# A change to a kernel

A Trainium2 kernel in Tile. Each change is traced through the code before it is run; then its result is given, and at the end why.

## The inputs

From the reference program:

~~~python
D_MODEL = 1024
BATCH = 1
SEQ = 1024
DEPTH = 1
CHUNK = 64
N_META = 16
EPS = 1e-6
ATT_HEADS = 8
ATT_KV_HEADS = 2
ATT_HEAD_DIM = 64
WINDOW = 128
WINDOW_CHUNKS = WINDOW // CHUNK
GLA_HEADS = 4
GLA_DK = 64
GLA_DV = 128
GLA_GATE_RANK = 16
GLA_GATE_TEMP = 16.0
D_FF = 2816
ATT_Q = ATT_HEADS * ATT_HEAD_DIM
ATT_KV = ATT_KV_HEADS * ATT_HEAD_DIM
GLA_QK = GLA_HEADS * GLA_DK
GLA_V = GLA_HEADS * GLA_DV
SPLITS = (ATT_Q, ATT_KV, ATT_KV, GLA_QK, GLA_QK, GLA_V, GLA_V, GLA_GATE_RANK, D_MODEL, D_MODEL)
D_IN = ATT_Q + 2 * ATT_KV + 2 * GLA_QK + 2 * GLA_V + GLA_GATE_RANK + 2 * D_MODEL
kernel_name = "hybrid_swa_sink_alibi_gla_macaron_meta"
_drawn_inputs = setup_inputs
def setup_inputs(seed: int = 0) -> dict:
    key = jax.random.key(seed)
    ks = jax.random.split(key, 24)
    f32 = jnp.float32
    def nrm(k, shape, scale):
        return jax.random.normal(k, shape, f32) * scale
    def gain(k, shape):
        return 1.0 + 0.02 * jax.random.normal(k, shape, f32)
    return {
        "x": nrm(ks[0], (BATCH, SEQ, D_MODEL), 1.0),
        "meta_tokens": nrm(ks[1], (N_META, D_MODEL), 1.0),
        "ffn1_norm": gain(ks[2], (DEPTH, D_MODEL)),
        "ffn1_w_gate": nrm(ks[3], (DEPTH, D_MODEL, D_FF), D_MODEL ** -0.5),
        "ffn1_w_up": nrm(ks[4], (DEPTH, D_MODEL, D_FF), D_MODEL ** -0.5),
        "ffn1_w_down": nrm(ks[5], (DEPTH, D_FF, D_MODEL), D_FF ** -0.5),
        "mix_norm": gain(ks[6], (DEPTH, D_MODEL)),
        "w_in": nrm(ks[7], (DEPTH, D_MODEL, D_IN), D_MODEL ** -0.5),
        "gla_gate_w": nrm(ks[8], (DEPTH, GLA_GATE_RANK, GLA_QK), GLA_GATE_RANK ** -0.5),
        "gla_gate_b": nrm(ks[9], (DEPTH, GLA_QK), 0.1),
        "gla_out_norm": gain(ks[10], (DEPTH, GLA_DV)),
        "att_sinks": nrm(ks[11], (DEPTH, ATT_HEADS), 1.0),
        "w_branch_att": nrm(ks[12], (DEPTH, ATT_Q, D_MODEL), ATT_Q ** -0.5),
        "w_branch_gla": nrm(ks[13], (DEPTH, GLA_V, D_MODEL), GLA_V ** -0.5),
        "w_out": nrm(ks[14], (DEPTH, D_MODEL, D_MODEL), D_MODEL ** -0.5),
        "ffn2_norm": gain(ks[15], (DEPTH, D_MODEL)),
        "ffn2_w_gate": nrm(ks[16], (DEPTH, D_MODEL, D_FF), D_MODEL ** -0.5),
        "ffn2_w_up": nrm(ks[17], (DEPTH, D_MODEL, D_FF), D_MODEL ** -0.5),
        "ffn2_w_down": nrm(ks[18], (DEPTH, D_FF, D_MODEL), D_FF ** -0.5),
        "final_norm": gain(ks[19], (D_MODEL,)),
    }
def setup_inputs(seed=0):
    import zlib
    import numpy as np
    out = dict(_drawn_inputs(seed))
    spreads = {}
    factors = {'ffn1_norm': 5.711,
     'mix_norm': 4.098,
     'gla_gate_b': 3.993,
     'gla_out_norm': 8.0,
     'att_sinks': 64.0,
     'ffn2_norm': 20.742,
     'final_norm': 8.045}
    for name, (base, spread) in spreads.items():
        noise = np.random.default_rng([zlib.crc32(name.encode()), seed]).standard_normal(out[name].shape)
        drawn = base * np.exp(spread * noise) if base else spread * noise
        out[name] = __import__('jax').numpy.asarray(drawn.astype(out[name].dtype))
    for name, factor in factors.items():
        out[name] = (out[name] * factor).astype(out[name].dtype)
    return out
~~~

## The kernel

This version passes the check below. Parts that the changes do not touch are left out, as marked.

~~~python
from contextlib import ExitStack
import concourse.bass as bass
import concourse.tile as tile
from concourse import mybir
from concourse.masks import make_identity
from concourse._compat import with_exitstack
F32 = mybir.dt.float32
F32R = mybir.dt.float32r
BF16 = mybir.dt.bfloat16
U32 = mybir.dt.uint32
I32 = mybir.dt.int32
AF = mybir.ActivationFunctionType
ALU = mybir.AluOpType
PSUM = bass.MemoryType.PSUM
P = 128
D = 1024
KT = D // P
S = 1024
NM = 16
T = S + NM
DFF = 2816
NF = DFF // P
# ... lines 23 to 26 left out
C_AQ, C_AK, C_AV, C_GQ, C_GK, C_GV, C_GR, C_GL, C_GA, C_GB = (
# ... lines 28 to 33 left out
):
    nc = tc.nc
    const = ctx.enter_context(tc.tile_pool(name="const", bufs=1))
    tmp = ctx.enter_context(tc.tile_pool(name="tmp", bufs=4))
    sml = ctx.enter_context(tc.tile_pool(name="sml", bufs=4))
    ps_singles = ExitStack()
    psp = ps_singles.enter_context(tc.tile_pool(name="psp", bufs=8, space=PSUM))
    dram = ctx.enter_context(tc.tile_pool(name="dram", bufs=1, space=bass.MemoryType.DRAM))
    w_main = ctx.enter_context(tc.tile_pool(name="wmain", bufs=6))
    r_main = ctx.enter_context(tc.tile_pool(name="rmain", bufs=2))
    def bank(name="ps"):
        return psp.tile([P, 512], F32, tag="ps", name=name)
    TP = 1088
    def atile(name, dt=F32, pool=None, cols=T):
        return (pool or act).tile([P, TP], dt, tag="a", name=name, align_bytes=256)[:, 32:32 + cols]
    TW = 520
    def ttile(name, dt=F32, n=512):
        return tmp.tile([P, TW], dt, tag="t", name=name)[:, 0:n]
# ... lines 52 to 61 left out
    def load_vectors(vs, eng):
        at, n = vs[0][0], sum(v[2] for v in vs)
        vrow = ttile("vrow")[0:32, 0:P]
        for a, v, k in vs:
            eng.dma_start(out=vrow[a - at:a - at + k, :], in_=v.rearrange("o (k p) -> (o k) p", p=P))
        def turn():
            vps = bank("vps")
            nc.tensor.transpose(vps[:, 0:n], vrow[0:n, :], ident[0:n, 0:n])
            nc.scalar.copy(vec[:, at:at + n], vps[:, 0:n])
        return turn
    def mm(ps, wh, wl, xh, xl, between=()):
        n = len(wh)
        for k in range(n):
            if k < len(between):
                between[k]()
            nc.tensor.matmul(ps, wh[k], xh[k], start=(k == 0), stop=False)
            nc.tensor.matmul(ps, wh[k], xl[k], start=False, stop=False)
            nc.tensor.matmul(ps, wl[k], xh[k], start=False, stop=(k == n - 1))
    def split(hi, lo, src):
        nc.scalar.copy(hi, src)
        nc.vector.tensor_sub(lo, src, hi.bitcast(F32))
    class Weights:
        def __init__(self, ws, rs):
            self.ws, self.rs, self.i, self.j = ws, rs, 0, 0
        def raw(self, views, eng=None):
            pool = self.rs[self.j % len(self.rs)]
            self.j += 1
            raw = pool.tile([P, 1024], F32, tag="raw", name="raw")
            for rows, dst, src in views:
                (eng or nc.sync).dma_start(out=dst(raw[rows, :]), in_=src)
            return raw
        def cut(self, raw, cols=1024, eng=None, pinned=False):
            pool = self.ws[self.i % len(self.ws)]
            self.i += 1
            hi = pool.tile([P, 1024], F32R, tag="w", name="whi", align_bytes=128)
            lo = pool.tile([P, 1024], F32R, tag="w", name="wlo", align_bytes=128)
            a = nc.scalar.copy(hi[:, 0:cols], raw[:, 0:cols])
            b = (eng or nc.vector).tensor_sub(lo[:, 0:cols], raw[:, 0:cols], hi[:, 0:cols].bitcast(F32))
            if pinned:
                tc.keep_in_program_order(a)
                tc.keep_in_program_order(b)
            return hi, lo
    ALLROWS = slice(0, P)
    def cols_view(w, c0, m=P, k=KT):
        return [(ALLROWS, lambda r: r[:, 0:k * m].rearrange("p (k m) -> p k m", k=k),
                 w[:, c0:c0 + m].rearrange("(k p) m -> p k m", p=P))]
    def rows_view(w, f):
        return [(ALLROWS, lambda r: r, w[f * P:(f + 1) * P, :])]
    def ktiles(hl, m=P, k=KT):
        return [[t[:, i * m:(i + 1) * m] for i in range(k)] for t in hl]
    PRODUCTS = (("b", "A11", "B11"), ("a", "A12", "B21"), ("b", "S2", "T2"), ("d", "S1", "T1"),
                ("b", "S3", "T3"), ("d", "S4", "B22"), ("b", "A22", "T4"))
    NAMES = [n for _, _, n in PRODUCTS]
    WHERE = ((0, 0), (0, 0), (0, 1), (4, 1), (4, 1), (0, 1), (4, 0))
    WB = 512
    LAST = 2
    NG = (NF - LAST) // 4
    ORDER = [0, NG - 1, *range(1, NG - 1)]
    def raw_tile():
        return r_main.tile([P, 1024], F32, tag="raw", name="raw")
    class Acc:
        def __init__(self, ps, n):
            if n <= 512:
                self.parts, self.all = [(ps[:, 0:n], 0, n)], ps[:, 0:n]
            else:
                k = n // 2
                self.parts = [(ps[:, i * 512:i * 512 + k], i * k, k) for i in range(2)]
                self.all = ps.rearrange("p (s n) -> p s n", s=2)[:, :, 0:k]
    class Seven:
        def __init__(self, name, n, acc, pools, wg, wu, wd, wide=None):
            self.n, self.acc, self.wide = n, acc, wide or n
            self.t_a, self.t_b, self.blk, self.s_pool, self.w_ext = pools
            self.wg, self.wu, self.wd = wg, wu, wd
            self.ring, self.slot = [w_main] * 6 + [self.w_ext] * 2, 0
            if wd is not None:
                self.mid_dram = dram.tile([2 * NG, 7, P, 2 * n], F32, name=f"{name}mid")
                self.last_dram = dram.tile([LAST, 2, P, 2 * n], F32, name=f"{name}last")
            self.tops = {k: [None] * 4 for k in ("B11", "B21", "B12", "B22", "T1", "T2", "T3", "T4")}
            self.pair, self.pending, self.here, self.spare = [], [], {}, None
            self.at = 0
        def block(self, name, dt=F32):
            return self.blk.tile([P, self.wide], dt, tag="h", name=name)[:, 0:self.n]
        def sum_tile(self):
            return self.s_pool.tile([P, WB], F32, tag="s", name="s") if self.s_pool else self.block("s")
        def by_parts(self, x):
            return x if self.n <= 512 else x.rearrange("p (s n) -> p s n", s=2)
        def operand(self, first, name, dt=F32R):
            pool = self.t_a if first else self.t_b
            if self.n % 32:
                return pool.tile([P, 2 * self.n], dt, tag="t", name=name)
            return pool.tile([P, 2 * self.n], dt, tag="t", name=name, align_bytes=128)
        def ring_tile(self, name):
            self.slot += 1
            return self.ring[(self.slot - 1) % len(self.ring)].tile([P, 1024], F32R, tag="w", name=name, align_bytes=128)
        def ext_tile(self):
            return self.w_ext.tile([P, 1024], F32, tag="w", name="raw2", align_bytes=128)
        def plain_raw(self, views, raw=None):
            raw = raw or raw_tile()
            for rows, dst, src in views:
                nc.sync.dma_start(out=dst(raw[rows, :]), in_=src)
            return raw
        def plain_cut(self, raw, eng=None, whole=True):
            hi, lo = self.ring_tile("whi"), self.ring_tile("wlo")
            def cut(at, n):
                nc.scalar.copy(hi[:, at:at + n], raw[:, at:at + n])
                (eng or nc.vector).tensor_sub(lo[:, at:at + n], raw[:, at:at + n], hi[:, at:at + n].bitcast(F32))
            if not whole:
                return (hi, lo), [lambda at=at: cut(at, WB) for at in (0, WB)]
            cut(0, 2 * WB)
            return hi, lo
        def plain_weights(self, views, raw=None):
            return self.plain_cut(self.plain_raw(views, raw))
        def halves(self, x, src, n=None):
            n = n or self.n
            nc.scalar.copy(x[:, 0:n], src)
            nc.vector.tensor_sub(x[:, n:2 * n], src, x[:, 0:n].bitcast(F32))
            return x
        def group(self, a1, a2):
            return Group(self, a1, a2)
        def keep(self, dst, src):
            hi, lo = [self.block(x, F32R) for x in ("kh", "kl")]
            nc.scalar.copy(hi, src)
            nc.vector.tensor_sub(lo, src, hi.bitcast(F32))
            nc.sync.dma_start(out=dst[:, 0:self.n], in_=hi.bitcast(F32))
            nc.sync.dma_start(out=dst[:, self.n:], in_=lo.bitcast(F32))
        def token_sums(self, ub, between):
            b11, b21, b12, b22 = ub[0][0:4], ub[0][4:8], ub[1][0:4], ub[1][4:8]
            for k in range(4):
                nc.vector.tensor_sub(b11[k], b12[k], b11[k])
                nc.vector.tensor_sub(b12[k], b22[k], b12[k])
                nc.vector.tensor_sub(b22[k], b22[k], b11[k])
            def cut(n, k, src):
                self.tops[n][k] = self.halves(self.operand(False, "tt"), src[k])
            for n, bs in (("T2", b22), ("T1", b11)):
                for k in range(4):
                    cut(n, k, bs)
                    between(n, k)
            def fourth(ks):
                for k in ks:
                    nc.vector.tensor_sub(b21[k], b21[k], b22[k])
                    cut("T4", k, b21)
            self.pending += [lambda k=k: cut("T3", k, b12) for k in range(4)] + [lambda k=k: fourth((k, k + 1)) for k in (0, 2)]
        def middle(self, f, m0, m1):
            if f >= NF - LAST:
                for c, x in enumerate((m0, m1)):
                    self.pending.append(lambda c=c, x=x: self.keep(self.last_dram[f - (NF - LAST), c], x))
                return
            self.pair.append((m0, m1))
            if f % 2 == 0:
                return
            (b11, b12), (b21, b22) = self.pair
            self.pair.clear()
            d = self.mid_dram[f // 2]
            t1, t2 = self.block("tm"), self.block("tm")
            def work(n, src, sums=()):
                def go():
                    for x in sums:
                        nc.vector.tensor_sub(*x)
                    if f == NF - LAST - 1:
                        self.here[n] = self.halves(self.down_tile(n), src)
                    else:
                        self.keep(d[NAMES.index(n)], src)
                return go
            self.pending.extend([
                work("B11", b11, [(t1, b12, b11)]), work("B21", b21, [(b12, b22, b12)]),
                work("T2", t2, [(t2, b22, t1)]), work("T1", t1, [(b21, b21, t2)]),
                work("T3", b12), work("B22", b22), work("T4", b21)])
        def pump(self):
            free = not self.pending
            if self.pending:
                self.pending.pop(0)()
            if self.spare:
                self.spare.turn(free and self.at > 0)
            self.at = (self.at + 1) % 7
        def gate_up(self, f):
            raws = []
            for w in (self.wg, self.wu):
                raws.append(raw_tile())
                nc.sync.dma_start(out=raws[-1].rearrange("p (k m) -> p k m", k=KT),
                                  in_=w[:, f * P:(f + 1) * P].rearrange("(k p) m -> p k m", p=P))
            g = Group(self, *raws)
            cols = [k * P for k in range(4)]
            v, pump = self.by_parts, self.pump
            def product(i):
                return g.product(i, g.weights(i), self.tops, cols, 0, f)
            b = product(0)
            g0, u1 = self.block("g0"), self.block("u1")
            nc.scalar.copy(v(g0), b)
            pump()
            a = product(1)
            nc.vector.tensor_add(v(g0), a, v(g0))
            g.sums(nc.vector)
            nc.scalar.activation(g0, g0, AF.Silu)
            pump()
            product(2)
            g1 = self.block("g1")
            nc.scalar.copy(v(g1), b)
            pump()
            d = product(3)
            nc.scalar.copy(v(u1), d)
            pump()
            product(4)
            nc.vector.tensor_add(v(u1), b, v(u1))
            pump()
            product(5)
            nc.vector.tensor_add(v(g1), d, v(g1))
            nc.scalar.activation(g1, g1, AF.Silu)
            pump()
            product(6)
            nc.vector.tensor_mul(v(g0), b, v(g0))
            nc.vector.tensor_mul(u1, u1, g1)
            pump()
            self.middle(f, g0, u1)
        def gate_ups(self, fs):
            for f in fs:
# ... lines 277 to 282 stand in the diff
            return self.operand(n in ("B11", "B21"), "tm")
        def load_t(self, turn, at, eng):
            n, pair = NAMES[at // 2], 2 * ORDER[turn] + at % 2
            if pair < 2 * NG - 1:
                x = self.down_tile(n)
                eng.dma_start(out=x.bitcast(F32), in_=self.mid_dram[pair, NAMES.index(n)])
                self.ts.setdefault((turn, n), []).append(x)
        def load_weights(self, step):
            kg, half = ORDER[step // 2], step % 2
            raws = []
            for r in (0, 4):
                m = 2 * half + r
                raw = raw_tile() if step % 2 else self.ext_tile()
                wv = self.wd[kg * 4 * P:(kg + 1) * 4 * P, m * P:(m + 2) * P].rearrange("(a b p) m -> p b a m", b=2, p=P)
                for b in range(2):
                    nc.sync.dma_start(out=raw[:, b * WB:(b + 1) * WB].rearrange("p (a m) -> p a m", a=2), in_=wv[:, b])
                raws.append(raw)
            return Group(self, *raws)
        def down(self, h_src):
            self.h = [[None] * 2 for _ in range(KT)]
            AHEAD, LATE = 2, 4
            self.ts, old, coming = {}, [(m, c) for m in range(KT) for c in range(2)], []
            group = self.load_weights(0)
            for at in range(14):
                self.load_t(0, at, nc.sync)
                if at == 3:
                    follow = self.load_weights(1)
            group.sums(nc.vector)
            made = [group.weights(i) for i in range(AHEAD)]
            for step in range(2 * NG):
                half = step % 2
                last = step == 2 * NG - 1
                for i, (r, c) in enumerate(WHERE):
                    slot = 7 * step + i
                    if i + AHEAD < 7:
                        made.append(group.weights(i + AHEAD))
                    elif not last:
                        if i + AHEAD == 7:
                            follow.sums(nc.gpsimd)
                        made.append(follow.weights(i + AHEAD - 7))
# ... lines 323 to 329 left out
                    pss = [group.product(i, w, ts, (j * P, 2 * P + j * P), j, step) for j in range(2)]
                    for j in range(2):
                        m = 2 * half + j + r
                        if self.h[m][c] is None:
                            self.h[m][c] = self.block("h2")
# ... lines 335 to 337 left out
                    if slot in (0, 1, 2, 4, 5, 7, 8):
                        self.pump()
                    if step and i in (1, 4):
# ... lines 341 to 343 left out
                        if old and not last:
                            m, c = old.pop(0)
                            x = ttile("old", n=self.n)
                            nc.sync.dma_start(out=x, in_=h_src[c, m])
                            coming.append((m, c, x))
                if not last:
                    group, follow = follow, self.load_weights(step + 2) if step + 2 < 2 * NG else None
        def load_last(self, first):
            mids = []
            for c in range(2):
                for f in range(LAST):
                    x = self.operand(first, "tl")
                    nc.sync.dma_start(out=x.bitcast(F32), in_=self.last_dram[f, c])
                    mids.append(x)
            ws = [self.plain_weights(rows_view(self.wd, NF - LAST + f), self.ext_tile()) for f in range(LAST)]
            return mids, ws
    class Group:
        def __init__(self, ffn, a1, a2):
            self.ffn = ffn
            self.a = {"A11": a1[:, 0:WB], "A12": a1[:, WB:], "A21": a2[:, 0:WB], "A22": a2[:, WB:]}
            self.accs = {}
        def sums(self, eng):
            a = self.a
            for s, x, y, add in (("S1", "A21", "A22", True), ("S2", "S1", "A11", False),
                                 ("S3", "A11", "A21", False), ("S4", "A12", "S2", False)):
                a[s] = self.ffn.sum_tile()
                (eng.tensor_add if add else eng.tensor_sub)(a[s], a[x], a[y])
        def weights(self, i):
            return self.ffn.halves(self.ffn.ring_tile("wop"), self.a[PRODUCTS[i][1]], WB)
        def product(self, i, w, ts, cols, which, turn):
            key = (PRODUCTS[i][0], which)
            first = key not in self.accs
            if first:
                self.accs[key] = Acc(self.ffn.acc(*key, turn), self.ffn.n)
            acc, n = self.accs[key], self.ffn.n
            for k, (x, c) in enumerate(zip(ts[PRODUCTS[i][2]], cols)):
                wh, wl = w[:, c:c + P], w[:, WB + c:WB + c + P]
                xh, xl = x if isinstance(x, tuple) else (x[:, 0:n], x[:, n:])
                for at, (y, z) in enumerate(((wh, xh), (wh, xl), (wl, xh))):
                    for ps, s0, sn in acc.parts:
                        nc.tensor.matmul(ps, y, z[:, s0:s0 + sn], start=(first and k == 0 and at == 0),
                                         stop=(at == 2 and k == len(cols) - 1), skip_group_check=True)
            return acc.all
    N1 = T // 2
    r1, ra, f1 = ExitStack(), ExitStack(), ExitStack()
    blk = r1.enter_context(tc.tile_pool(name="blk1", bufs=17, side="right"))
    t_a = ra.enter_context(tc.tile_pool(name="ta1", bufs=8, side="right"))
    t_b = f1.enter_context(tc.tile_pool(name="tb1", bufs=20))
    w_ext = f1.enter_context(tc.tile_pool(name="wext1", bufs=2))
    shift1 = w_ext.tile([P, 32], F32, name="shift1", bufs=1)
    nc.gpsimd.memset(shift1, 0.0)
    s_pool = f1.enter_context(tc.tile_pool(name="sums1", bufs=4))
# ... lines 396 to 404 left out
    ffn1 = Seven("f1", N1, acc1, (t_a, t_b, blk, s_pool, w_ext), ffn1_w_gate, ffn1_w_up, ffn1_w_down)
    xt = [ffn1.operand(False, f"x{t}", F32)[:, 0:D] for t in range(9)]
    racc = ffn1.operand(False, "racc", F32)
    kept = {(f, c): ffn1.operand(False, "kept") for c in range(2) for f in range(LAST)}
    extra = [ffn1.operand(False, "rawx", F32)[:, 0:1024] for _ in range(2)]
    def load_x(t, eng):
        eng.dma_start(out=xt[t], in_=x[t * P:(t + 1) * P, :])
    xs = sml.tile([P, 9], F32, tag="xs", name="xs", bufs=1)
    rt = sml.tile([P, 9], F32, tag="rt", name="rt", bufs=1)
    nc.scalar.activation(xs[:, 0:1], eps_t, AF.Sqrt)
# ... lines 415 to 418 left out
        for _ in range(n):
# ... lines 420 to 445 left out
    B = [[None] * KT, [None] * KT]
# ... lines 447 to 469 left out
    def first_put(q, m, ps):
# ... lines 471 to 473 left out
        g, cols = vec[:, G1 + m:G1 + m + 1], slice(c0, c0 + n)
        hi, lo = B[0][m][:, cols], B[0][m][:, N1 + c0:N1 + c0 + n]
        nc.scalar.activation(hi, ps, AF.Copy, scale=g)
        nc.vector.scalar_tensor_tensor(lo, ps, g, hi.bitcast(F32), op0=ALU.mult, op1=ALU.subtract)
# ... lines 478 to 485 left out
    def second_put(q, m, ps):
# ... lines 487 to 489 left out
        raw = s_pool.tile([P, WB], F32, tag="s", name="xr")[:, 0:n]
        u, hi = ub[1][m][:, c0:c0 + n], B[1][m][:, c0:c0 + n]
# ... lines 492 to 505 left out
        for lo, k, w, at in ((t0, 2, P, 0),) + (((8, 1, NM, 256),) if q == 1 else ()):
# ... lines 507 to 522 left out
    def head_products(q, ws, hooks, both=False):
        c, c0, n = CH[q]
        pss = [bank(x)[:, 0:n] for x in ("pg", "pu")]
        at = 0
        for i, k in [(i, k) for k in range(KT) for i in range(2)] if both else [(i, k) for i in range(2) for k in range(KT)]:
# ... lines 528 to 530 left out
            wh, wl = [w[:, k * P:(k + 1) * P] for w in ws[i]]
            xh, xl = B[c][k][:, c0:c0 + n], B[c][k][:, N1 + c0:N1 + c0 + n]
# ... lines 533 to 541 left out
    def head_out(f, q, pss=None):
        c, c0, n = CH[q]
        x, a = kept[f, c], ttile("a")[:, 0:n]
        hi, lo = x[:, c0:c0 + n], x[:, N1 + c0:N1 + c0 + n]
# ... lines 546 to 559 left out
    for i in range(2):
        w, parts = ffn1.plain_cut(head_raws[i], None, False)
        heads[0].append(w)
        cuts.append(parts)
    def cut(f, i, eng=None):
        return lambda: heads[f].append(ffn1.plain_cut(head_raws[2 * f + i], eng))
# ... lines 566 to 614 left out
    ffn1.tops.update(B11=B[0][0:4], B21=B[0][4:8], B12=B[1][0:4], B22=B[1][4:8])
    out_c, ends = [None] * 2, []
    def more(f, hooks):
        ws = [ffn1.plain_weights(cols_view(w, f * P)) for w in (ffn1_w_gate, ffn1_w_up)]
# ... lines 619 to 636 left out
    dbl.update(down=False, a=ExitStack(), b=ExitStack())
    dbl["pools"] = [dbl[x].enter_context(tc.tile_pool(name=f"psd{x}", bufs=1, space=PSUM, side=side, reuse_waits="tile"))
# ... lines 639 to 645 left out
    class Lane:
        def __init__(self, tile):
            self.tile, self.job, self.at = tile, None, 0
        def raw(self, n, k):
# ... lines 650 to 659 left out
        def pre(self, src, hi, lo, n, k):
            to = gu_dram[FIRST[k - 4]][n] if k >= 4 else wo_dram[n][k]
            hi, lo = hi.bitcast(F32R), lo.bitcast(F32R)
# ... lines 663 to 672 left out
            t = [self.raw(n, k) for n in ("A21", "A22", "A11")] + [self.tile("ph")]
# ... lines 674 to 718 left out
    mids, ws = ffn1.load_last(True)
# ... lines 720 to 733 left out
    def double(name, at=None):
        turns[0] += 1
        return two_banks((turns[0] - 1) % 4 if at is None else at, name)
    accs = [sums1[:, c * N1:(c + 1) * N1] for c in range(2)]
# ... lines 738 to 744 left out
        for w, lo, hi, d in ((P, 0, 4, dg), (NM // 2, 4, 5, dm)):
# ... lines 746 to 757 left out
    def scaled(m, c):
        u = ub[m][c]
        nc.vector.scalar_tensor_tensor(u, u, vec[:, GM + m:GM + m + 1], accs[c], op0=ALU.mult, op1=ALU.mult)
        for to, at, n in ((c * 512, 0, 512), (S + 8 * c, 512, NM // 2)):
            hi, lo = u_hi[m][:, to:to + n], u_lo[m][:, to:to + n]
# ... lines 763 to 766 left out
    raws = [wt.raw(v) for v in plain_views[0:2]]
# ... lines 768 to 773 left out
    for c in range(2):
# ... lines 775 to 777 left out
        for m in range(KT):
            if (c, m) == (1, 6):
                dbl["a"].close()
                singles.append(ctx.enter_context(tc.tile_pool(name="psa", bufs=4, space=PSUM, side="right")))
            acc = Acc(double("pd", m % 4 if c == 0 else PLACES[m]), N1)
            n = 0
            for f in range(LAST):
                x, w = mids[LAST * c + f], [y[:, m * P:(m + 1) * P] for y in ws[f]]
                for y, c0 in ((w[0], 0), (w[0], N1), (w[1], 0)):
                    for ps, s0, sn in acc.parts:
                        nc.tensor.matmul(ps, y, x[:, c0 + s0:c0 + s0 + sn], start=(n == 0), stop=(n == 3 * LAST - 1),
                                         skip_group_check=True)
# ... lines 790 to 811 left out
    singles.append(ctx.enter_context(tc.tile_pool(name="psb", bufs=4, space=PSUM)))
    def bank(name="ps"):
        bank_turn[0] += 1
        return singles[(bank_turn[0] - 1) // 2 % 2].tile([P, 512], F32, tag="ps", name=name)
# ... lines 816 to 852 left out
    def together(pairs, hooks=()):
        pss = [(i, c0, n, bank("pj")) for i, (c0, n) in pairs]
        for k in range(KT):
            if k in hooks:
                hooks[k]()
            for i, c0, n, ps in pss:
                wh, wl = [w[k] for w in hw[i]]
                xh, xl = u_hi[k][:, c0:c0 + n], u_lo[k][:, c0:c0 + n]
# ... lines 861 to 863 left out
        for i, c0, n, ps in pss:
            plain_evac[i](ps, c0, n)
    GR = 2 * NM
    def low_weights():
        raw = wt.raw(cols_view(w_in, C_GL, NM))
# ... lines 869 to 908 left out
    b11, b21, b12, b22 = [[ub[r + k][c][:, 0:512] for k in range(4)] for r, c in ((0, 0), (4, 0), (0, 1), (4, 1))]
# ... lines 910 to 916 left out
    for n, bs, first in (("T2", b22, True), ("T1", b11, True), ("T3", b12, False)):
# ... lines 918 to 924 left out
    g8.tops.update(B11=[halves_of(k, 0) for k in range(4)], B21=[halves_of(4 + k, 0) for k in range(4)],
                   B22=[halves_of(4 + k, 1) for k in range(4)])
    for k in range(4):
        hi, lo = halves_of(k, 1)
# ... lines 929 to 960 left out
        ps = bank("z")[:, 0:n]
        nc.tensor.matmul(ps, gw[:, p * P:(p + 1) * P], glow[0:3 * GR, c0:c0 + n], start=True, stop=True)
        nc.scalar.activation(e, ps, AF.Abs, bias=bg)
        nc.vector.tensor_scalar(b, ps, bg, 0.0, op0=ALU.add, op1=ALU.min)
# ... lines 965 to 983 left out
        at = lambda i: by(b)[:, :, i:i + 1].to_broadcast([P, n // P, P])
        nc.vector.tensor_tensor(by(d), at(P - 1), by(b), op=ALU.subtract)
        nc.vector.tensor_tensor(by(f), by(b), at(63), op=ALU.subtract)
# ... lines 987 to 1005 left out
    AHEAD, cols = 2, [k * P for k in range(4)]
    g8.ring = [w_main] * 6
    group, follow = gate_weights(0), gate_weights(2)
# ... lines 1009 to 1012 left out
    for m in range(0, 16, 2):
        others = [decay(*x) for x in pieces.pop(0)] if m >= KT else []
        xs = {}
# ... lines 1016 to 1026 left out
        group, follow = follow, gate_weights(m + 4) if m + 4 < 16 else None
# ... lines 1028 to 1030 left out
    wt.ws = [w_main]
    def project_units(views, chunks, evac):
        state = {}
        def unit(c0, n):
            if "w" not in state:
                state["w"] = ktiles(wt.cut(wt.raw(views)))
            wh, wl = state["w"]
# ... lines 1038 to 1043 left out
    qp = right.enter_context(tc.tile_pool(name="qp", bufs=1, side="right", reuse_waits="tile"))
    mix, att = ExitStack(), ExitStack()
    g_pool = mix.enter_context(tc.tile_pool(name="gp", bufs=3))
    ap_ = att.enter_context(tc.tile_pool(name="att", bufs=1, reuse_waits="tile"))
    MB = 18
    KB = P + MB
    W = 3 * 64 + MB
    qs = [qp.tile([P, 16, 256], F32R, tag="qs", name=f"qs{g}", bufs=2, align_bytes=128) for g in range(2)]
    kh = [ap_.tile([P, 8 * KB], F32R, name=f"kh{g}") for g in range(2)]
    kl = ap_.tile([P, 8 * KB], F32R, name="kl")
# ... lines 1054 to 1088 left out
    def ev_k(ps, c0, n):
        fr, p0 = min(n, S - c0) // P, c0 // P
        parts = [(lambda t, p: blocks(t)[p, p0:p0 + fr, MB:KB], lambda p: ps[p, 0:fr * P].rearrange("p (a b) -> p a b", b=P))]
# ... lines 1092 to 1140 left out
        ps = bank("vt")
# ... lines 1142 to 1170 left out
        ps = [bank("sp"), bank("sp")]
# ... lines 1172 to 1192 left out
    def turn(s):
# ... lines 1194 to 1199 left out
        s.parts = []
        for off, k, vj, vk in kinds:
# ... lines 1202 to 1205 left out
            lo = ap_.tile([P, 512], F32R, tag="pt", name="ptl", bufs=6)[0:k, :]
            split(hi, lo, ps[0:k, :])
            s.parts.append((hi, lo, vz[vj % 3][0:k, vk, :]))
    def attend(s):
        c = s.c
        po = bank("po")
        for g in range(2):
            ops = []
            for hi, lo, v in s.parts:
                cols = slice(g * 256, g * 256 + 256)
# ... lines 1216 to 1220 left out
        for g, own, other in groups:
            cols = slice(g * 256, g * 256 + 256)
            nc.scalar.copy(qs[0][own, c, :], po[own, cols])
            nc.scalar.copy(t[own, 0:256], po[other, cols])
        for g, own, other in groups:
            cols = slice(g * 256, g * 256 + 256)
# ... lines 1227 to 1239 left out
    def branch_weights(state, views, k=4):
        raw = wt.raw(views)
        state["w"] = ktiles(wt.cut(raw, pinned=True), 2 * P, k)
    def branch_units(views, y, m0, load, evac, k=4, state=None):
        state = {} if state is None else state
        def unit(m, c0, n):
            if "w" not in state:
                state["w"] = ktiles(wt.cut(wt.raw(views)), 2 * P, k)
            wh, wl = state["w"]
# ... lines 1249 to 1388 left out
    for _ in range(4):
# ... lines 1390 to 1418 left out
    HALF = 512
    right = ctx.enter_context(ExitStack())
    blk = right.enter_context(tc.tile_pool(name="blk", bufs=17, side="right"))
    w_ext = right.enter_context(tc.tile_pool(name="wext2", bufs=2, side="right"))
    s_pool = right.enter_context(tc.tile_pool(name="sums2", bufs=4, side="right"))
# ... lines 1424 to 1426 left out
    ffn2 = Seven("f2", HALF, acc2, [None, None, blk, s_pool, w_ext], ffn2_w_gate, ffn2_w_up, ffn2_w_down)
    tops, block = ffn2.tops, ffn2.block
    wtop, cut_w, STEPS = {}, {}, MIXED
    def weights_of(i, k):
        x = cut_w[i, k] = ffn2.ring_tile("wop")
        pin(nc.sync.dma_start(out=x.bitcast(F32), in_=wo_dram[STEPS[i][1]][k]))
    ffn2.ring, ffn2.slot = [w_ext] * 2 + [w_main] * 6, 0
# ... lines 1434 to 1464 left out
    ffn2.t_a = t_a
    def scales_total(acc):
        ps = bank("tot")
# ... lines 1468 to 1484 left out
    accs = [None] * 2
# ... lines 1486 to 1491 left out
    def finished(c, m, ps=None):
# ... lines 1493 to 1525 left out
    work[5, 1].append(lambda: state.update(dg=scales_total(accs[0])))
    work[5, 2].append(lambda: scales_spread(accs[0], state["dg"]))
    def first_tops(ks):
        for k in ks:
            rescale(k, 0)
        xs = [ffn2.operand(True, "tb") for _ in ks]
        for k, x in zip(ks, xs):
            tops["B11" if k < 4 else "B21"][k % 4] = x
            nc.scalar.copy(x[:, 0:HALF], ub[0][k])
        for k, x in zip(ks, xs):
# ... lines 1536 to 1539 left out
    def head_load(j, i):
        x = head_w[j, i] = ffn2.ring_tile("wop")
        pin(nc.sync.dma_start(out=x.bitcast(F32), in_=gu_dram[FIRST[j]][PRODUCTS[i][1]]))
    AHEAD = 7
# ... lines 1544 to 1550 left out
    for n, (i, k) in enumerate(steps):
        kind, _, name = STEPS[i]
        loads[n + AHEAD]()
        fresh = kind not in banks
        if fresh:
            banks[kind] = [bank(f"p{kind}") for _ in range(4)]
        w, x = cut_w.pop((i, k)), wtop[name, k]
        for j in range(4):
            wh, wl = w[:, j * P:(j + 1) * P], w[:, WB + j * P:WB + (j + 1) * P]
            for at, (y, z) in enumerate(((wh, x[:, 0:HALF]), (wh, x[:, HALF:2 * HALF]), (wl, x[:, 0:HALF]))):
                nc.tensor.matmul(banks[kind][j], y, z, start=(fresh and k == 0 and at == 0), stop=(at == 2 and k == 3),
                                 skip_group_check=True)
# ... lines 1563 to 1566 left out
        if k == 3:
            for j in range(4):
                ps = banks[kind][j]
                if i == 0:
                    waiting.append(lambda j=j, ps=ps: started(0, j, ps))
                elif i == 1:
                    waiting.append(lambda j=j, ps=ps: finished(0, j, ps))
# ... lines 1574 to 1591 left out
    f2 = ctx.enter_context(ExitStack())
    ffn2.t_b = f2.enter_context(tc.tile_pool(name="tb", bufs=20))
    shift = ffn2.t_b.tile([P, 32], F32, name="shift", bufs=1)
    nc.gpsimd.memset(shift, 0.0)
    NH = range(len(FIRST))
    HB11, HB12, HB21, HB22 = ub[0][0:4], ub[1][0:4], ub[0][4:8], ub[1][4:8]
    def head_product(j, i, ps, first, between={}):
# ... lines 1599 to 1602 left out
        for k, x in enumerate(tops[PRODUCTS[i][2]]):
            wh, wl, xh, xl = w[:, k * P:(k + 1) * P], w[:, WB + k * P:WB + (k + 1) * P], x[:, 0:HALF], x[:, HALF:]
            for at, (y, z) in enumerate(((wh, xh), (wh, xl), (wl, xh))):
                nc.tensor.matmul(ps, y, z, start=(first and k == 0 and at == 0), stop=(at == 2 and k == 3), skip_group_check=True)
# ... lines 1607 to 1609 left out
        return singles[1].tile([P, 512], F32, tag="ps", name=name)
    def cut_top(name, bs):
        tops[name] = [ffn2.halves(ffn2.operand(False, "tt"), x) for x in bs]
    hb, hg0, hg1, hu1 = [], [], [], []
    for j in NH:
        hb.append(singles[0].tile([P, 512], F32, tag="ps", name="pb"))
        head_product(j, 0, hb[j], True, {1: lambda: state.update(dg=scales_total(accs[1]))} if j == 2 else {})
        hg0.append(s_pool.tile([P, WB], F32, tag="s", name="hg0"))
        nc.scalar.copy(hg0[j], hb[j])
        if j != 1:
            first_tops((4, 5) if j == 0 else (6, 7))
    for j in NH:
        ps = other_bank("pa")
        head_product(j, 1, ps, True, {0: lambda: scales_spread(accs[1], state["dg"])} if j == 0 else {})
        if j == 0:
            for m in range(4, KT):
                rescale(m, 1)
        elif j == 1:
            cut_top("B22", HB22)
        else:
            for m in range(4):
                rescale(m, 1)
            for k in range(4):
                nc.vector.tensor_sub(HB11[k], HB12[k], HB11[k])
        nc.vector.tensor_add(hg0[j], ps, hg0[j])
    manual.__exit__(None, None, None)
    cut_top("T1", HB11)
    for j in NH:
        ps = other_bank("pe")
        head_product(j, 5, ps, True)
        hg1.append(ttile("hg1"))
        nc.scalar.copy(hg1[j], ps)
        if j == 0:
            for k in range(4):
                nc.vector.tensor_sub(HB12[k], HB22[k], HB12[k])
        elif j == 1:
            for k in range(4):
                nc.vector.tensor_sub(HB22[k], HB22[k], HB11[k])
        else:
            cut_top("T2", HB22)
    for j in NH:
        ps = other_bank("pd")
        head_product(j, 3, ps, True)
        hu1.append(block("u1"))
        nc.scalar.copy(hu1[j], ps)
        nc.vector.tensor_add(hg1[j], ps, hg1[j])
    cut_top("T3", HB12)
    for j in NH:
# ... lines 1658 to 1663 stand in the diff
    for j in NH:
        head_product(j, 4, hb[j], False)
        nc.vector.tensor_add(hu1[j], hb[j], hu1[j])
        g = block("g0")
        nc.scalar.activation(g, hg0[j], AF.Silu)
        hg0[j] = g
    for j in NH:
        head_product(j, 6, hb[j], False)
# ... lines 1672 to 1678 stand in the diff
    gfin = ffn2.operand(False, "gfin", F32)
    nc.sync.dma_start(out=gfin, in_=final_norm.partition_broadcast(P))
    def turned(t):
        c, at = t // 4, (t % 4) * P
        xt = ffn2.operand(True, "xt", F32)
        for half in range(2):
            ps = bank("hT")
            for i in range(4):
                nc.tensor.transpose(ps[:, i * P:(i + 1) * P], h2[half * 4 + i][c][:, at:at + P], ident)
            nc.scalar.copy(xt[:, half * 512:half * 512 + 512], ps)
        return xt
    def products(t, half):
        c, at = t // 4, (t % 4) * P
        ps = bank("pd")
        for f in range(LAST):
            xh, xl = [mids[LAST * c + f][:, o + at:o + at + P] for o in (0, HALF)]
            wh, wl = [y[:, half * 512:half * 512 + 512] for y in ws[f]]
            nc.tensor.matmul(ps, xh, wh, start=(f == 0), stop=False)
            nc.tensor.matmul(ps, xh, wl, start=False, stop=False)
            nc.tensor.matmul(ps, xl, wh, start=False, stop=(f == LAST - 1))
        return ps
    def tail(t, xt, pss, late):
        ss = sml.tile([P, 2], F32, tag="ss", name="ss", bufs=2)
        rs = sml.tile([P, 1], F32, tag="rf", name="rf")
        for half, ps in enumerate(pss):
            y = xt[:, half * 512:half * 512 + 512]
            add_half(y, ps)
            nc.scalar.activation(ttile("sq"), y, AF.Square, accum_out=ss[:, half:half + 1])
            if late and half == 0:
                nc.gpsimd.tensor_mul(y, y, gfin[:, 0:512])
        nc.vector.tensor_add(rs, ss[:, 0:1], ss[:, 1:2])
        nc.scalar.activation(rs, rs, AF.Sqrt, bias=eps_t, scale=1.0 / D)
# ... lines 1711 to 1730 left out
def kernel(**inputs):
# ... lines 1732 to 1736 left out
    for name in _INS:
# ... lines 1738 to 1741 left out
        args.append(nc.dram_tensor(f"in_{name}", a.shape, mybir.dt.from_np(a.dtype), kind="ExternalInput").ap())
    args.append(nc.dram_tensor("out_0", (S, D), F32, kind="ExternalOutput").ap())
# ... lines 1744 to 1747 left out
~~~

## The check

Each version is built for the chip and then run in the instruction-level simulator with its race detector on. The run must end, and the outputs must be finite and agree with the reference within bounds. A version can fail by a data race, a semaphore race, a deadlock, NaN or inf, wrong values, a read of memory that it has not written, or a refusal by the build. The simulator fills memory that was never written with NaN and refuses most reads of bytes that still belong to an earlier tile. Tile gives a tile its slot at its first write; tiles of one tag take their slots in the order in which the code first writes them, while other ready work may be reordered; a deadlock over slots is found when the kernel is built. The race detector takes semaphore waits and drains, with what follows from them, as order. Queue order serves between TensorE's matmuls and transposes, except in the row-tile case below; on another engine it does not order a compute instruction's write after an earlier compute instruction's read, whatever the distance. It also counts as data races, when nothing orders them, two engines on one PSUM bank and 32-partition quadrant, reads included; two matmuls from different row tiles of one tiling mode into one bank and quadrant; and two Pool instructions in which different Q7 cores both read or both write the same 16 partitions, the cores being counted from each operand's start partition. A wait on an engine's compute instruction covers its earlier compute instructions. Most reads of SBUF or PSUM bytes last written under another tensor's name are refused, padding included.

## Change 1, to the kernel above

~~~diff
--- before.py
+++ after.py
@@ -277,6 +277,117 @@
                 if f == fs[-1]:
                     self.ring = [w_main] * 6
                 self.gate_up(f)
+        def inner_sums(self, bs):
+            q = self.n // 2
+            x1, x2, x3, x4 = [self.inner_pool.tile([P, 2 * self.n], F32R, tag="ti", name="ti", align_bytes=128) for _ in range(4)]
+            sub, lo = nc.vector.tensor_sub, lambda x, k: x.bitcast(F32)[:, self.n + k * q:self.n + k * q + q]
+            for k in range(2):
+                b11, b12 = bs[k][:, 0:q], bs[k][:, q:]
+                b21, b22 = bs[2 + k][:, 0:q], bs[2 + k][:, q:]
+                sub(lo(x1, k), b12, b11)
+                sub(lo(x2, k), b22, lo(x1, k))
+                sub(lo(x3, k), b22, b12)
+                sub(lo(x4, k), b21, lo(x2, k))
+            def cut(x):
+                raw = x.bitcast(F32)[:, self.n:]
+                nc.scalar.copy(x[:, 0:self.n], raw)
+                nc.vector.tensor_sub(x[:, self.n:], raw, x.bitcast(F32)[:, 0:self.n])
+            self.pending += [lambda x=x: cut(x) for x in (x2, x1, x3, x4)]
+            def parts(x, at):
+                return x[:, at:at + q], x[:, self.n + at:self.n + at + q]
+            b = self.tops["B21"]
+            self.inner = {n: [parts(x, k * q) for k in range(2)] for n, x in (("T1", x1), ("T2", x2), ("T3", x3), ("T4", x4))}
+            for n, r, c in (("B11", 0, 0), ("B21", 2, 0), ("B22", 2, q)):
+                self.inner[n] = [parts(b[r + k], c) for k in range(2)]
+        def inner_weights(self, a1, a2):
+            h = WB // 2
+            a = {"A11": a1[:, 0:h], "A12": a1[:, h:], "A21": a2[:, 0:h], "A22": a2[:, h:]}
+            x, y = ttile("si"), ttile("si")
+            for n, d, add, u, v in (("S1", x[:, 0:h], True, "A21", "A22"), ("S2", x[:, h:], False, "S1", "A11"),
+                                    ("S3", y[:, 0:h], False, "A11", "A21"), ("S4", y[:, h:], False, "A12", "S2")):
+                a[n] = d
+                (nc.vector.tensor_add if add else nc.vector.tensor_sub)(d, a[u], a[v])
+            ws = []
+            for i, (_, n, _) in enumerate(PRODUCTS):
+                if i % 2 == 0:
+                    w = self.ring_tile("wop")
+                ws.append(w[:, i % 2 * WB:i % 2 * WB + WB])
+                nc.scalar.copy(ws[-1][:, 0:h], a[n])
+                nc.vector.tensor_sub(ws[-1][:, h:], a[n], ws[-1][:, 0:h].bitcast(F32))
+            return ws
+        def inner_product(self, i, w, ps, first):
+            h = WB // 2
+            for k, (xh, xl) in enumerate(self.inner[PRODUCTS[i][2]]):
+                wh, wl = w[:, k * P:k * P + P], w[:, h + k * P:h + k * P + P]
+                for at, (y, z) in enumerate(((wh, xh), (wh, xl), (wl, xh))):
+                    nc.tensor.matmul(ps, y, z, start=(first and k == 0 and at == 0), stop=(at == 2 and k == 1), skip_group_check=True)
+        def two_features(self, f):
+            raws = []
+            for w in (self.wg, self.wu):
+                for i in range(2):
+                    raws.append(raw_tile() if i else self.ext_tile())
+                    nc.sync.dma_start(out=raws[-1].rearrange("p (k m) -> p k m", k=KT),
+                                      in_=w[:, (f + i) * P:(f + i + 1) * P].rearrange("(k p) m -> p k m", p=P))
+            cols, q = [k * P for k in range(4)], self.n // 2
+            gs = [Group(self, raws[i], raws[2 + i]) for i in range(2)]
+            pump = self.pump
+            def product(j, i):
+                return gs[j].product(i, gs[j].weights(i), self.tops, cols, 0, f)
+            b = product(0, 0)
+            g0 = [self.block("g0"), self.block("g0")]
+            nc.scalar.copy(g0[0], b)
+            ws = self.inner_weights(gs[0].a["A12"], gs[1].a["A12"])
+            pump()
+            h0, h1 = slice(0, q), slice(q, 2 * q)
+            ps = {k: bank(f"i{k}")[:, 0:q] for k in "bad"}
+            def inner(i):
+                k = PRODUCTS[i][0]
+                self.inner_product(i, ws[i], ps[k], i in (0, 1, 3))
+                return ps[k]
+            add = nc.vector.tensor_add
+            add(g0[0][:, h0], inner(0), g0[0][:, h0])
+            add(g0[0][:, h0], inner(1), g0[0][:, h0])
+            b = inner(2)
+            add(g0[0][:, h1], b, g0[0][:, h1])
+            d = inner(3)
+            nc.scalar.copy(g0[1][:, h1], d)
+            b = inner(4)
+            add(g0[1][:, h1], b, g0[1][:, h1])
+            d = inner(5)
+            add(g0[0][:, h1], d, g0[0][:, h1])
+            b = inner(6)
+            nc.scalar.copy(g0[1][:, h0], b)
+            pump()
+            for j in range(2):
+                if j:
+                    b = product(1, 0)
+                    add(g0[1], b, g0[1])
+                    pump()
+                    pump()
+                else:
+                    b = gs[0].accs["b", 0].all
+                g, x0 = gs[j], g0[j]
+                g.sums(nc.vector)
+                nc.scalar.activation(x0, x0, AF.Silu)
+                product(j, 2)
+                g1, u1 = self.block("g1"), self.block("u1")
+                nc.scalar.copy(g1, b)
+                pump()
+                d = product(j, 3)
+                nc.scalar.copy(u1, d)
+                pump()
+                product(j, 4)
+                add(u1, b, u1)
+                pump()
+                product(j, 5)
+                add(g1, d, g1)
+                nc.scalar.activation(g1, g1, AF.Silu)
+                pump()
+                product(j, 6)
+                nc.vector.tensor_mul(x0, b, x0)
+                nc.vector.tensor_mul(u1, u1, g1)
+                pump()
+                self.middle(f + j, x0, u1)
         def add_half(self, hm, ps):
             nc.vector.scalar_tensor_tensor(hm, ps, 0.5, hm, op0=ALU.mult, op1=ALU.add)
         def down_tile(self, n):
@@ -1658,6 +1769,8 @@
         head_product(j, 2, hb[j], False)
         nc.vector.tensor_add(hg1[j], hb[j], hg1[j])
         nc.scalar.activation(hg1[j], hg1[j], AF.Silu)
+    ffn2.inner_pool = f2.enter_context(tc.tile_pool(name="ti", bufs=4))
+    ffn2.inner_sums(HB21)
     for k in range(4):
         nc.vector.tensor_sub(HB21[k], HB21[k], HB22[k])
     cut_top("T4", HB21)
@@ -1672,7 +1785,10 @@
         nc.vector.tensor_mul(hg0[j], hb[j], hg0[j])
         nc.vector.tensor_mul(hu1[j], hu1[j], hg1[j])
         ffn2.middle(FIRST[j], hg0[j], hu1[j])
-    ffn2.gate_ups(range(1, NF - LAST))
+    ffn2.gate_up(1)
+    ffn2.ring = [w_main] * 6
+    for f in range(2, NF - LAST, 2):
+        ffn2.two_features(f)
     ffn2.down(h2_dram)
     mids, ws = ffn2.load_last(False)
     h2, add_half = ffn2.h, ffn2.add_half
~~~

### Trace

1. Hunk by hunk.
   - Hunk 1 adds five methods. `inner_sums` takes four `[P, 1024]` F32R tiles of tag "ti". `inner_weights` takes two `ttile("si")` and four ring tiles. `inner_product` issues 256-column matmuls. `two_features` uses four raw tiles, two Groups and three `bank` tiles for the inner products.
   - Hunk 2 opens pool "ti" (bufs=4) in `f2` and calls `inner_sums(HB21)` before HB21 is overwritten.
   - Hunk 3 replaces `gate_ups(range(1, 20))` by `gate_up(1)`, a ring of six `w_main` slots, and `two_features(f)` for f = 2, 4, ..., 18.

2. Does the second-level algebra hold? `a1` is A12 of feature f (gate rows k = 4..7) and `a2` is the same of f+1. With h = 256, A11 covers k = 4, 5 and A12 covers k = 6, 7. B21 splits into row pairs 0-1 and 2-3 and token halves q = 256.
   - The sums are T1 = B12-B11, T2 = B22-T1, T3 = B22-B12, T4 = B21-T2.
   - Bank b accumulates A11·B11, then S2·T2, S3·T3 and A22·T4. Bank a holds A12·B21. Bank d holds S1·T1, then adds S4·B22.
   - `g0[0][h0]` gets b(0)+a(1), which is C11. `g0[0][h1]` gets b(2)+d(5), which is C12. `g0[1][h1]` gets d(3)+b(4), which is C22. `g0[1][h0]` gets b(6), which is C21.
   These are the four quadrants, added to A11·B11 of each feature.

3. Are the start flags right? `i in (0, 1, 3)` opens b, a and d once each, in separate `bank` tiles. Later products have start=False over the same 256 columns, whose bits are set. VectorE and ScalarE reads between them leave the bits alone, as the Trainium skill's PSUM page states. In Group, key ("b", 0) starts at product 0 and ("d", 0) at product 3. Key ("a", 0) is never opened, and nothing reads it.

4. Who writes the inner operands before their first read? `sub(lo(x1, k), b12, b11)` fills columns 512..767 for k=0 and 768..1023 for k=1, so the raw half is whole. `cut` writes columns 0..511, then replaces the raw half in place element by element. The four cuts sit at the head of `pending`, and `gate_up(1)` pumps seven times, so all four precede f=2. The B11, B21 and B22 parts come from `tops["B21"]`, already split by `first_tops`. `inner_sums` is traced before `tensor_sub(HB21[k], HB21[k], HB22[k])`, so it reads untouched HB21. The values are sound.

5. Rings and blocks. At f=2, `product(0, 0)` takes one ring tile and `inner_weights` four more: five of six. Each later weight waits for an earlier matmul, already traced. Two `si` tiles fit tmp's four slots. The raws are ext, raw, ext, raw: two slots in each pool, both Groups of a pair fit, and the next pair waits for their release. `g.sums` uses the four `s` tiles, first for j=0 and then for j=1, whose sums follow j=0's last reader only through slot release. j=0's `weights(i)` calls are all traced before j=1's sums are first written, so no cycle appears.
   Blocks: with seven works pending from the previous pair, four middles, two `tm` and two keep tiles live beside g0, g0, g1, u1, making 12 of 17. A pair pumps 2+5+7 = 14 times, enough for at most eight pending works.

6. The last pair, f=18: `middle(19, ...)` meets `f == NF - LAST - 1`, so its works go to `down_tile`, pumped inside `down` as before. The pair order 18, 19 satisfies `f % 2`. Nothing shifts in `mid_dram` indices: `d = self.mid_dram[f // 2]` gets 1..8 from f = 3..17.

7. PSUM: three `bank` tiles join `acc2`'s tiles. `bank` picks from `singles`, four slots each. `acc2` is among the lines left out, so its choice of slots cannot be counted. Printed demand is small: one b accumulator for gs[0], three inner banks, then gs[1]'s b and d. The first-level b of gs[0] is held across the inner section, and four live banks fit in eight.

8. Is there SBUF room for 4 × 4096 = 16384 more bytes? Live at the opening of "ti", per partition:
   - tmp: 4 × 520 × 4 = 8320
   - wmain: 6 × 4096 = 24576
   - rmain: 2 × 4096 = 8192
   - blk: 17 × 2048 = 34816
   - wext2: 2 × 4096 = 8192
   - sums2: 4 × 2048 = 8192
   - tb: 20 × 4096 = 81920, plus the 128-byte `shift`
   The constructor line of `t_a` is left out, but its minimum follows from printed lines. `first_tops` puts B11 and B21, eight tiles, in `operand(True, "tb")`, and all eight stay read through the gate/up phase. That is at least 8 × 4096 = 32768.
   The sum is 8320+24576+8192+34816+8192+8192+81920+128+32768 = 207104, before `const` and `sml`.

9. Against the limit: the Trainium skill's SBUF page gives 224 KiB active less 16 KiB of descriptor scratch, about 208 KiB or 212992 bytes. Before the change, 207104 fits with 5888 left for constants. With "ti" it is 223488, which is 10496 over, beyond the 5 KiB margin, even with const and sml at zero.

10. Could some listed pool be closed by then? `w_main`, `r_main` and `tmp` are entered on `ctx` and used in `two_features`. blk, wext2 and sums2 are on `right`, and `block`, `ext_tile` and `sum_tile` use them. tb is in the same `f2`, holding T1..T4 and B22: exactly 20 tiles. None can be gone.
    As a cross-check, the first FFN in the passing code has tb1 83200, ta1 33280, blk1 35360, wext1 8192, sums1 8192, wmain 24576, rmain 8192 and tmp 8320, in all 209312 bytes. That also lies just under 212992, so it does not contradict the limit. Only a builder that gave out the full 229376 bytes would admit 223488 plus constants.

11. Weighing: algebra, flags, first writes, rings and block counts close on printed lines; the slots of `acc2` stay unseen. The one failure found is `tc.tile_pool(name="ti", bufs=4)`, which asks for 16 KiB where under 6 KiB remain. It would be met at build, before any run. The forecast is a refusal for lack of SBUF space, the doubt being whether the usable size is exactly 208 KiB.

Verdict before the run: the build refuses it (chance of passing: 26 in 100).

### Result

The version was refused by the build.

~~~text
ValueError: Not enough space for pool "ti" with 16.09375 kb per partition, max_allocated=0 in MemoryType.SB. There was 3.65625 kb per partition left
  Pool allocated at kernel.py:1772
  line 1861, in kernel: hybrid_kernel(tc, *args)
~~~

## Trying a fix

Steps 8 and 9 found this fault. The message's 16.09375 kb for pool "ti" is their 16384 bytes plus 96 of padding; 3.65625 kb (3744 bytes) was left, so 12736 bytes are missing. A repair can use homes already paid for: four `blk` and two `w_main` slots.

~~~diff
--- before.py
+++ after.py
@@ -280,6 +280,9 @@
         def inner_sums(self, bs):
             q = self.n // 2
-            x1, x2, x3, x4 = [self.inner_pool.tile([P, 2 * self.n], F32R, tag="ti", name="ti", align_bytes=128) for _ in range(4)]
-            sub, lo = nc.vector.tensor_sub, lambda x, k: x.bitcast(F32)[:, self.n + k * q:self.n + k * q + q]
+            def pair_of(t):
+                return t[:, 0:self.n], t[:, self.n:2 * self.n]
+            x1, x2 = [pair_of(w_main.tile([P, 1024], F32R, tag="w", name="ti", align_bytes=128)) for _ in range(2)]
+            x3, x4 = [(self.block("tih", F32R), self.block("til", F32R)) for _ in range(2)]
+            sub, lo = nc.vector.tensor_sub, lambda x, k: x[1][:, k * q:k * q + q].bitcast(F32)
             for k in range(2):
                 b11, b12 = bs[k][:, 0:q], bs[k][:, q:]
@@ -290,14 +293,14 @@
                 sub(lo(x4, k), b21, lo(x2, k))
             def cut(x):
-                raw = x.bitcast(F32)[:, self.n:]
-                nc.scalar.copy(x[:, 0:self.n], raw)
-                nc.vector.tensor_sub(x[:, self.n:], raw, x.bitcast(F32)[:, 0:self.n])
+                raw = x[1].bitcast(F32)
+                nc.scalar.copy(x[0], raw)
+                nc.vector.tensor_sub(x[1], raw, x[0].bitcast(F32))
             self.pending += [lambda x=x: cut(x) for x in (x2, x1, x3, x4)]
             def parts(x, at):
-                return x[:, at:at + q], x[:, self.n + at:self.n + at + q]
+                return x[0][:, at:at + q], x[1][:, at:at + q]
             b = self.tops["B21"]
             self.inner = {n: [parts(x, k * q) for k in range(2)] for n, x in (("T1", x1), ("T2", x2), ("T3", x3), ("T4", x4))}
             for n, r, c in (("B11", 0, 0), ("B21", 2, 0), ("B22", 2, q)):
-                self.inner[n] = [parts(b[r + k], c) for k in range(2)]
+                self.inner[n] = [parts(pair_of(b[r + k]), c) for k in range(2)]
         def inner_weights(self, a1, a2):
             h = WB // 2
@@ -1770,5 +1773,4 @@
         nc.vector.tensor_add(hg1[j], hb[j], hg1[j])
         nc.scalar.activation(hg1[j], hg1[j], AF.Silu)
-    ffn2.inner_pool = f2.enter_context(tc.tile_pool(name="ti", bufs=4))
     ffn2.inner_sums(HB21)
     for k in range(4):
~~~

No new pool is asked for, so the space total returns to that of the passing kernel. The gate/up peak in `blk` rises from step 5's 12 to 16 of 17, and `w_main` keeps four free slots, just what `inner_weights` holds at once. All six slots come free after f=18, before `down` needs them. The risk is a slot cycle around the head products, whose weight loads and blocks are partly left out, or a fault in the unseen `acc2`. Chance of passing: 68 in 100.

The patched version was refused by the build.

~~~text
DOES NOT COMPILE: [INTERNAL_ERROR] [NCC_INLA001] Unhandled exception with message: === BIR verification failed ===
Reason: Instruction output is consumed by FP32r matmult I-15902 but is not rounded to FP32r
Instruction: I-15557
Opcode: TensorTensor
Instruction Source: (TensorTensor: I-15557)Source Kernel "kernel:"File "kernel.py",line 291
Output index: 0
Argument AP:
Access Pattern: [[1024,128],[1,256]]
Offset: 512
Memory Location: {ti_15551}@SB<0,46976>(128x4096)#Internal DebugInfo: <ti_15551||[128, 1024]>
[cut]
~~~

### A second try, on top of the first

The first try's space fault is gone: the message has no pool "ti", and the fault now shown was hidden behind it. The verifier refuses I-15557, a TensorTensor at line 291 that writes 256 columns from offset 512 of a [128, 1024] tile named ti. The rest is cut. That is `sub(lo(x1, k), b12, b11)` with k=0: `lo` views the low half as F32 through `bitcast`, so the raw difference goes unrounded into a tile that `inner_product` feeds to FP32r matmuls. The later `cut` over the same bytes does not excuse it. Change 1 keeps raw and low parts in one place for all four sums, and the first patch kept that. A repair must supply separate F32 raws; writing them as F32R would round away the low part. `blk` can lend four until the cuts.

~~~diff
--- before.py
+++ after.py
@@ -282,7 +282,7 @@
             def pair_of(t):
                 return t[:, 0:self.n], t[:, self.n:2 * self.n]
-            x1, x2 = [pair_of(w_main.tile([P, 1024], F32R, tag="w", name="ti", align_bytes=128)) for _ in range(2)]
-            x3, x4 = [(self.block("tih", F32R), self.block("til", F32R)) for _ in range(2)]
-            sub, lo = nc.vector.tensor_sub, lambda x, k: x[1][:, k * q:k * q + q].bitcast(F32)
+            x1, x2 = [(*pair_of(w_main.tile([P, 1024], F32R, tag="w", name="ti", align_bytes=128)), self.block("tr")) for _ in range(2)]
+            x3, x4 = [(self.block("tih", F32R), self.block("til", F32R), self.block("tr")) for _ in range(2)]
+            sub, lo = nc.vector.tensor_sub, lambda x, k: x[2][:, k * q:k * q + q]
             for k in range(2):
                 b11, b12 = bs[k][:, 0:q], bs[k][:, q:]
@@ -293,5 +293,5 @@
                 sub(lo(x4, k), b21, lo(x2, k))
             def cut(x):
-                raw = x[1].bitcast(F32)
+                raw = x[2]
                 nc.scalar.copy(x[0], raw)
                 nc.vector.tensor_sub(x[1], raw, x[0].bitcast(F32))
~~~

Every operand of the inner matmuls is now written only as F32R, by `cut` or by `first_tops`, and the raws never reach a matmul. The cuts of x2 and x1 go to `w_main` and each frees a raw before x3 and x4 take blocks. With six head blocks, `gate_up(1)` then peaks at about 15 of 17. The risk is that `blk` is fuller than counted around `inner_sums`, or that a slot cycle or an `acc2` bank fault comes next. Chance of passing: 66 in 100.

The patched version passed the check.

The build, the simulator run and the race detector pass the patched version, which was not run on a chip. Both faults are cured; the change stays whole, but it gives up two `w_main` and four `blk` slots. The block peaks were not measured. "That is `sub(lo(x1, k), b12, b11)`" is wrong: line 291 is `sub(lo(x2, k), b22, lo(x1, k))`. "By `cut` or by `first_tops`" omits the weights, which `inner_weights` writes.

## Why change 1 failed

The deciding rule is in the first message: a pool must fit in the space left per partition. Before the change no pool was opened there, and the inner sums did not exist.

The second rule is the build's own, shown once the space fault was gone. An arithmetic instruction, such as this `tensor_sub`, that writes into a tile that an FP32r matmul reads must round its output to FP32r, and a later rounded write over the same bytes does not excuse an unrounded one. The older code keeps to it: `halves` takes its source from a separate F32 tile and writes both halves as F32R. Its DMA loads through `x.bitcast(F32)`, as in `load_t`, are accepted.

On a chip. The build refuses this version, so no program exists and nothing reaches a chip.

The trace in hindsight. The forecast was right, for the right cause. Steps 8 and 9 decided it. Step 1 is false in "Hunk 1 adds five methods": it adds four, `inner_sums`, `inner_weights`, `inner_product` and `two_features`. Step 10's total for the first FFN leaves out the 128 bytes of `shift1` in `wext1`; with them it is 209440, still under 212992. Step 8 inferred the size of the `t_a` pool from `first_tops`, its own line being left out. The 3744 bytes reported agree with the bound of 5888 before `const` and `sml`. They fit a usable size of 208 KiB but do not prove it, since the full sizes of `const`, `sml` and `t_a` are not printed.

Step 4 saw that `cut` replaces the raw half in place and asked only about order and values, so it missed the second fault; step 11's "The one failure found" was therefore not the only one. Step 7's list of banks omits the d accumulator that `product(0, 3)` opens for gs[0]. Its slots rested on the omitted `acc2`. The patched version leaves the PSUM code and the inner algebra as they were, and its pass bears them out for the check; the version of change 1 itself never ran.

To carry over. When a change opens a new SBUF pool beside long-lived ones, add up in bytes per partition every pool still open at that line, and compare what remains with bufs times tile size before studying the arithmetic. Then look at every writer of each F32R matmul operand: a `tensor_sub` or other arithmetic instruction must not park a raw F32 value in a tile that the matmul reads, even if it is overwritten later. A slot that another tile used for raw F32 before is no fault of this kind.
